# A change to a kernel

A Trainium2 kernel in Tile for eight cores. Each change is traced through the code before it is run; then its result is given, and at the end why.

## The inputs

From the reference program:

~~~python
D_MODEL = 1024
BATCH = 1
SEQ = 2048
DEPTH = 1
CHUNK = 64
Q_BLOCK = 128
MEM_LEN = 256
EPS = 1e-6
MLA_HEADS = 4
MLA_Q_RANK = 256
MLA_KV_RANK = 128
MLA_NOPE = 64
MLA_ROPE = 32
MLA_V = 128
ROPE_THETA = 10000.0
FOX_HEADS = 4
FOX_DIM = 64
CHK_HEADS = 4
CHK_DIM = 64
CHK_LEFT = 8
BAND = (CHK_LEFT + 1) * CHUNK
REL_MAX = 128
REL_SIZE = (CHUNK - 1) + REL_MAX + 1
A_WIDTH = MLA_HEADS * MLA_V
B_WIDTH = FOX_HEADS * FOX_DIM
C_WIDTH = CHK_HEADS * CHK_DIM
MIX_WIDTH = A_WIDTH + B_WIDTH + C_WIDTH
IN_SIZES = (MLA_Q_RANK, MLA_KV_RANK, MLA_ROPE,
            B_WIDTH, B_WIDTH, B_WIDTH, FOX_HEADS,
            C_WIDTH, C_WIDTH, C_WIDTH)
IN_WIDTH = sum(IN_SIZES)
IN_SPLIT_POINTS = tuple(int(v) for v in np.cumsum(IN_SIZES)[:-1])
CROSS_HEADS = 4
CROSS_DIM = 128
CROSS_WIDTH = CROSS_HEADS * CROSS_DIM
FFN_HIDDEN = ((-(-(8 * D_MODEL) // 3) + 255) // 256) * 256
kernel_name = 'hybrid_mla_fox_chunkrel_block'
_drawn_inputs = setup_float32
def setup_float32(seed: int = 0) -> dict:
    key = jax.random.key(0)
    ks = jax.random.split(key, 24)
    def nrm(k, shape, fan_in):
        return jax.random.normal(k, shape, jnp.float32) * (fan_in ** -0.5)
    def gain(k, shape):
        return 1.0 + 0.05 * jax.random.normal(k, shape, jnp.float32)
    L = DEPTH
    return {
        'x': jax.random.normal(ks[0], (BATCH, SEQ, D_MODEL), jnp.float32),
        'mem': jax.random.normal(ks[1], (BATCH, MEM_LEN, D_MODEL), jnp.float32),
        'norm_mix': gain(ks[2], (L, D_MODEL)),
        'w_in': nrm(ks[3], (L, D_MODEL, IN_WIDTH), D_MODEL),
        'q_norm': gain(ks[4], (L, MLA_Q_RANK)),
        'w_uq': nrm(ks[5], (L, MLA_Q_RANK, MLA_HEADS * (MLA_NOPE + MLA_ROPE)), MLA_Q_RANK),
        'kv_norm': gain(ks[6], (L, MLA_KV_RANK)),
        'w_ukv': nrm(ks[7], (L, MLA_KV_RANK, MLA_HEADS * (MLA_NOPE + MLA_V)), MLA_KV_RANK),
        'f_bias': jax.random.uniform(ks[8], (L, FOX_HEADS), jnp.float32, minval=1.0, maxval=4.0),
        'rel_bias': 0.3 * jax.random.normal(ks[9], (L, CHK_HEADS, REL_SIZE), jnp.float32),
        'out_norm': gain(ks[10], (L, MIX_WIDTH)),
        'w_o': nrm(ks[11], (L, MIX_WIDTH, D_MODEL), MIX_WIDTH),
        'norm_cross': gain(ks[12], (L, D_MODEL)),
        'norm_mem': gain(ks[13], (L, D_MODEL)),
        'w_cq': nrm(ks[14], (L, D_MODEL, CROSS_WIDTH), D_MODEL),
        'w_ckv': nrm(ks[15], (L, D_MODEL, 2 * CROSS_WIDTH), D_MODEL),
        'w_co': nrm(ks[16], (L, CROSS_WIDTH, D_MODEL), CROSS_WIDTH),
        'norm_ffn': gain(ks[17], (L, D_MODEL)),
        'w_gu': nrm(ks[18], (L, D_MODEL, 2 * FFN_HIDDEN), D_MODEL),
        'w_down': nrm(ks[19], (L, FFN_HIDDEN, D_MODEL), FFN_HIDDEN),
        'final_norm': gain(ks[20], (D_MODEL,)),
    }
def setup_float32(seed=0):
    import zlib
    import numpy as np
    out = dict(_drawn_inputs(seed))
    spreads = {}
    factors = {'norm_cross': 8.0, 'norm_mem': 8.0, 'norm_ffn': 8.0}
    for name, (base, spread) in spreads.items():
        noise = np.random.default_rng([zlib.crc32(name.encode()), seed]).standard_normal(out[name].shape)
        drawn = base * np.exp(spread * noise) if base else spread * noise
        out[name] = jnp.asarray(drawn.astype(out[name].dtype))
    for name, factor in factors.items():
        out[name] = (out[name] * factor).astype(out[name].dtype)
    return out
def setup_inputs():
    return {k: jnp.asarray(v).astype(jnp.bfloat16) for k, v in setup_float32(0).items()}
~~~

## The kernel

This version passes the check below. Parts that the changes do not touch are left out, as marked.

~~~python
from contextlib import ExitStack
import ml_dtypes
import numpy as np
import concourse.bass as bass
from concourse import mybir
F16, BF, F32 = mybir.dt.float16, mybir.dt.bfloat16, mybir.dt.float32
ACT = mybir.ActivationFunctionType
OP = mybir.AluOpType
AX = mybir.AxisListType.X
GROUPS = [list(range(8))]
EPS = 1e-6
NEG = -1.0e30
S = 2048
D = 1024
# ... lines 15 to 17 left out
G_MIX, G_CROSS, G_MEM, G_FFN, G_OUT, G_Q, G_KV, G_N = 0, 8, 16, 24, 32, 40, 42, 43
# ... lines 19 to 21 left out
def _constants():
# ... lines 23 to 41 left out
    masks = np.concatenate(
# ... lines 43 to 47 left out
    rope = np.stack([np.concatenate([c, c]), np.concatenate([-s, s])], axis=1).astype(np.float32)
    eye = np.eye(128, dtype=np.float16)
    cst = np.concatenate([eye, eye[:, ::-1]], axis=1)
    tri = (k <= q).astype(np.float32)
    return masks, np.ascontiguousarray(rope), np.ascontiguousarray(cst), tri
def kernel(tc, ins, outs):
# ... lines 54 to 56 left out
    masks_d = nc.inline_tensor(masks_np, name="masks_c")
    rope_d = nc.inline_tensor(rope_np, name="rope_c")
    cst_d = nc.inline_tensor(cst_np, name="cst_c")
    tri_d = nc.inline_tensor(tri_np, name="tri_c")
# ... lines 61 to 63 left out
    sel_d = nc.inline_tensor(sel_np, name="sel_c")
    ext_d = nc.dram_tensor("ext_scratch", [1024], BF)
    nc.scalar.preload_act_table_set("natural_log_exp_and_others")
    es = ExitStack()
    psum = es.enter_context(tc.psum_pool(name="psum", bufs=1))
    per = es.enter_context(tc.sbuf_pool(name="per", bufs=1, side="left"))
    turn = [0]
    def pa(name):
        return psum.tile([128, 1024], F32, name=name, tag="a", bufs=2)
    def pbank(name, tag):
        return psum.tile([128, 512], F32, name=name, tag=tag, bufs=2)
    def pb(name):
        turn[0] += 1
        return pbank(name, "bc"[turn[0] % 2])
    def pt(name):
        turn[0] += 1
        return psum.tile([128, 8, 128], F16, name=name, tag="bc"[turn[0] % 2], bufs=2)
# ... lines 81 to 162 stand in the diff
        act(ss[:], ss[:], ACT.Exp, scale=-0.5)
    def rms_block(src, dst, junk, on_act=True):
        ss = stat.tile([128, 1], F32, name="ss", bufs=4)
        if on_act:
            act(junk, src, ACT.Square, accum_out=ss[:])
        else:
# ... lines 169 to 186 stand in the diff
    w_cq = wp.tile([128, 8, 512], BF, name="w_cq")
# ... lines 188 to 197 stand in the diff
    junk = ep.tile([128, D], BF, name="junk")
    junk2 = ep.tile([128, D], BF, name="junk2")
    hn = ep.tile([128, 2, D], F16, name="hn", tag="hn")
# ... lines 201 to 216 stand in the diff
            mm(lat[:, t * 256 : t * 256 + 256], w_in[:, k, t * 128 : t * 128 + 128], hT[:, k, :], start=(first and t == 0), stop=last, skip_group_check=True)
        mm(lkf[:, 0:256], w_in[:, k, 256:384], hT[:, k, :], start=first, stop=last, skip_group_check=True)
# ... lines 219 to 225 stand in the diff
                hT[:, k, :],
                start=(first and t % 2 == 0),
# ... lines 228 to 233 stand in the diff
    uqr = ep.tile([128, 8, 32], BF, name="uqr")
    uqv = w_uq[:].rearrange("p k (h n) -> p (k h) n", h=4)
    pool.tensor_copy(uqr[:, :, 0:16], uqv[:, :, 80:96])
    pool.tensor_copy(uqr[:, :, 16:32], uqv[:, :, 64:80])
    ukn = ep.tile([128, 4, 64], BF, name="ukn")
    pool.tensor_copy(ukn[:], w_ukv[:, :, 0:64])
    mn = ep.tile([128, 2, D], F16, name="mn", tag="hn")
    for b in range(2):
        rms_block(mem_t[:, b, :], mn[:, b, :], (junk, junk2)[b][:], on_act=(b == 0))
    pool.tensor_tensor(
        strip[:], strip[:], masks[:, 512:1280].rearrange("k (u q) -> k u q", u=6), OP.add
    )
    lsq = ep.tile([128, 3, 256], BF, name="lsq")
    act(lsq[:, 0:2], lat[:].rearrange("p (t n) -> p t n", t=2), ACT.Square)
    act(lsq[:, 2], lkf[:, 0:256], ACT.Square)
    z = ep.tile([128, 2, 4], F32, name="z")
    dve.tensor_tensor(
        z[:], lkf[:, 256:264].rearrange("t (b h) -> t b h", b=2), fb[:].unsqueeze(1).to_broadcast([128, 2, 4]), OP.add
# ... lines 252 to 287 stand in the diff
    mm(lss[:, 0:256], o256[:], lsq[:, 1, :], start=False, stop=True)
    mm(lss[:, 256:512], o128[:], lsq[:, 2, :], start=True, stop=True)
    lr = ep.tile([128, 512], F32, name="lr")
    act(lr[:], lss[:], ACT.Ln, bias=eps[:])
    act(lr[:], lr[:], ACT.Exp, scale=-0.5)
    cn = ep.tile([128, 3, 256], F16, name="cn")
    for t in range(3):
        dve.scalar_tensor_tensor(
            cn[:, t, :], (lat[:, t * 256 : t * 256 + 256] if t < 2 else lkf[:, 0:256]), g[:, G_Q + t : G_Q + t + 1],
            lr[:, (t // 2) * 256 : (t // 2) * 256 + 256], OP.mult, OP.mult,
        )
    za = ep.tile([128, 2, 4], F32, name="za")
    act(za[:], z[:], ACT.Abs)
    act(za[:], za[:], ACT.Exp, scale=-1.0)
    act(za[:], za[:], ACT.Ln, bias=one[:])
    dve.tensor_scalar(z[:], z[:], 0.0, None, OP.min)
    dve.tensor_tensor(z[:], z[:], za[:], OP.subtract)
# ... lines 305 to 326 stand in the diff
    ur = pa("ur")
    for h in range(4):
        for k in range(2):
            mm(uq[0:96, h * 256 : h * 256 + 256], w_uq[:, k, h * 96 : h * 96 + 96], cn[:, k, :], start=(k == 0), stop=(k == 1))
    for h in range(4):
        for k in range(2):
            mm(ur[64:96, h * 256 : h * 256 + 256], uqr[:, k * 4 + h, :], cn[:, k, :], start=(k == 0), stop=(k == 1))
    for gp in range(2):
        kn = pb("kn")
        mm(kn[:, 0:256], ukn[:, 2 * gp : 2 * gp + 2, :].rearrange("p h n -> p (h n)"), cn[:, 2, :], start=True, stop=True)
        for zz in range(2):
            h = 2 * gp + zz
            nc.scalar.copy(
                sm[0:64, 2 * h : 2 * h + 2, 128:384],
                kn[zz * 64 : zz * 64 + 64, 0:256].unsqueeze(1).to_broadcast([64, 2, 256]),
            )
    nc.scalar.copy(sm[0:64, :, 0:128], uq[0:64, :].rearrange("d (s t) -> d s t", s=8))
    qt = ep.tile([128, 4, 256], F32, name="qt")
    q2 = ep.tile([128, 4, 256], F32, name="q2")
    dve.tensor_tensor(qt[64:96], uq[64:96, :].rearrange("d (h t) -> d h t", h=4), cosb.unsqueeze(1).to_broadcast([32, 4, 256]), OP.mult)
    dve.tensor_tensor(q2[64:96], ur[64:96, :].rearrange("d (h t) -> d h t", h=4), sinb.unsqueeze(1).to_broadcast([32, 4, 256]), OP.mult)
    pool.tensor_tensor(kt[64:96, 0, :], kt[64:96, 0, :], kt[64:96, 1, :], OP.add)
    pool.tensor_copy(sm[64:96, :, 128:384], kt[64:96, 0, :].unsqueeze(1).to_broadcast([32, 8, 256]))
    dve.tensor_tensor(
        sm[64:96, :, 0:128], qt[64:96].rearrange("d h (p t) -> d (h p) t", p=2), q2[64:96].rearrange("d h (p t) -> d (h p) t", p=2), OP.add
    )
    for b in range(2):
# ... lines 354 to 369 stand in the diff
    for b in range(2):
        for k in range(8):
            mm(mkv[:, 256 + b * 128 : 384 + b * 128], mT[:, k, b * 128 : b * 128 + 128], w_ckv[:, k, :], start=(k == 0), stop=(k == 7))
    mk1 = ep.tile([128, 256], F32, name="mk1")
    smk = ep.tile([128, 256], F16, name="smk")
    dve.tensor_scalar(mk1[:], mkv[:, 0:256], sel[:, 0:1], None, OP.mult)
    dve.scalar_tensor_tensor(smk[:], mkv[:, 256:512], sel[:, 1:2], mk1[:], OP.mult, OP.add)
    with tc.collective(replica_groups=GROUPS, shared_outs=[kvr[:]], sems=1) as cc:
        i0 = cc.remote_dma_broadcast_einops(kvr[:], smk[:], remote_sem=cc.sems[0], repeat="R p f -> S p R f")
        cc.wait_inc(cc.sems[0], i0, acquire=[kvr[:]])
    early.close()
    nc.sync.dma_start(out=w_o[:, 0:4, :], in_=ins["w_o"][0, 0:512].rearrange("(k p) n -> p k n", p=128))
    nc.sync.dma_start(out=w_o[0:64, 4:8, :], in_=ins["w_o"][0, 512:768].rearrange("(k p) n -> p k n", p=64))
    nc.sync.dma_start(out=w_o[64:128, 4:8, :], in_=ins["w_o"][0, 768:1024].rearrange("(k p) n -> p k n", p=64))
    nc.sync.dma_start(out=w_cq[:], in_=ins["w_cq"][0].rearrange("(k p) n -> p k n", p=128))
    nc.sync.dma_start(out=w_co[:], in_=ins["w_co"][0].rearrange("(k p) n -> p k n", p=128))
    la = es.enter_context(tc.sbuf_pool(name="late", bufs=1, side="left"))
    x1 = la.tile([128, 2, D], F32, name="x1")
    w_dn = la.tile([128, NF, D], BF, name="w_dn")
    gu = es.enter_context(tc.sbuf_pool(name="gu", bufs=4, side="left"))
    wdn_r = ins["w_down"][0].rearrange("(f p) n -> p f n", p=128)
    wgu_r = ins["w_gu"][0].rearrange("(k p) (s n) -> p k s n", p=128, s=2)
    def load_gu(c):
        wg = gu.tile([128, 8, 2, 256], BF, name="wg")
        for s_ in range(2):
            nc.sync.dma_start(out=wg[:, :, s_, :], in_=wgu_r[:, :, s_, c * 256 : c * 256 + 256])
        return wg
    wgs = [load_gu(c) for c in range(4)]
    for lo in range(0, NF, 4):
# ... lines 399 to 411 left out
    def max_tile(kd, qv, kv, i, r0, n, mx, slot, bias):
        def run():
            t = pbank("mxs", "c")
            mm(t[:, 0 : n * 256], qv[0:kd, i, :], kv[0:kd, r0 : r0 + n, :], start=True, stop=True)
            for c, (lh, rh) in enumerate(bias):
                if lh is not None:
                    mm(t[:, c * 128 : c * 128 + 128], lh, rh, start=False, stop=True, skip_group_check=True)
            dve.tensor_reduce(mx[:, i, slot : slot + 1], t[:, 0 : n * 256], AX, OP.max)
        return run
    def causal_max(kd, qv, kv, mask, mx):
        steps = []
        for i in range(8):
            for r0 in range(0, i + 1, 2):
                n = min(2, i + 1 - r0)
                bias = []
                if r0 + n == i + 1:
                    bias = [(None, None)] * (2 * n - 2) + [(mask[:, 0, :], ident), (mask[:, 1, :], ident)]
                steps.append(max_tile(kd, qv, kv, i, r0, n, mx, r0 // 2, bias))
        return steps
    def causal_main(kd, qv, kv, mask, scale, pv, finish):
        steps = []
        for hf in range(2):
            na = 4 * hf + 4
            hold = {}
            for a in range(na):
                i0 = max(a, 4 * hf)
                n = 4 * hf + 4 - i0
                off = (i0 - 4 * hf) * 128
                def scores(a=a, i0=i0, n=n, hf=hf, hold=hold):
                    t = pa("st").rearrange("k (j q) -> k j q", j=2)
                    for jj in range(2):
                        mm(t[:, jj, 0 : n * 128], kv[0:kd, a, jj * 128 : jj * 128 + 128], qv[0:kd, i0 : i0 + n, :], start=True, stop=True)
                        if a >= 4 * hf:
                            mm(t[:, jj, 0:128], ident, mask[:, jj, :], start=False, stop=True, skip_group_check=True)
                    p = pp.tile([128, 2, 512], F16, name="p")
                    act(p[:, :, 0 : n * 128], t[:, :, 0 : n * 128], ACT.Exp, scale=scale)
                    hold[a] = p
                def values(a=a, n=n, off=off, na=na, hf=hf, hold=hold):
                    if a == 0:
                        hold["acc"] = [pbank("acc", "b") for _ in pv(0, 0)]
                    p = hold.pop(a)
                    for jj in range(2):
                        for o, lh in zip(hold["acc"], pv(a, jj)):
                            mm(o[:, off : off + n * 128], lh, p[:, jj, 0 : n * 128], start=(a == 0 and jj == 0), stop=(a == na - 1 and jj == 1), skip_group_check=True)
                    if a == na - 1:
                        finish(hf, hold["acc"])
                steps.append((scores, values))
        return steps
    def finish_aug(dst, vlo):
        dlo = 64 - vlo
        def f(hf, acc):
            o = acc[0]
            rec = pp.tile([128, 512], F32, name="rec")
            act(rec[dlo : dlo + 64, :], o[dlo : dlo + 64, :], ACT.Ln)
            act(rec[vlo : vlo + 64, :], rec[dlo : dlo + 64, :], ACT.Exp, scale=-1.0)
            dve.tensor_tensor(
                dst[vlo : vlo + 64, hf * 4 : hf * 4 + 4, :],
                o[vlo : vlo + 64, :].rearrange("d (i t) -> d i t", i=4),
                rec[vlo : vlo + 64, :].rearrange("d (i t) -> d i t", i=4),
                OP.mult,
            )
        return f
    def finish_mla(hf, acc):
        rec = pp.tile([128, 512], F32, name="rec")
        act(rec[:], acc[1][:], ACT.Ln)
        act(rec[:], rec[:], ACT.Exp, scale=-1.0)
        dve.tensor_tensor(
            sy[:, 1, hf * 4 : hf * 4 + 4, :],
            acc[0][:].rearrange("d (i t) -> d i t", i=4),
# ... lines 481 to 488 stand in the diff
    for i in range(8):
        lo = max(0, i - 2)
# ... lines 491 to 501 stand in the diff
    dve.tensor_tensor_scan(inc[:], ones32[:, 0:16], lf[:], 0.0, OP.mult, OP.add)
    dve.tensor_copy(pre[:, 1:16], inc[:, 0:15])
    cps = pbank("cps", "c")
    mm(cps[:, 0:16], tri[:], lf[:], start=True, stop=False)
    mm(cps[:, 0:16], ones32[:], pre[:], start=False, stop=True)
    crow = at.tile([128, 16, 3], F16, name="crow")
    hi32 = at.tile([128, 16], F32, name="hi32")
    dve.memset(crow[:, :, 0:1], 8.0)
    dve.tensor_scalar(crow[:, :, 1], cps[:, 0:16], -1.0, None, OP.mult)
    dve.tensor_copy(hi32[:], crow[:, :, 1])
    dve.tensor_tensor(hi32[:], hi32[:], cps[:, 0:16], OP.add)
    dve.tensor_scalar(crow[:, :, 2], hi32[:], -1.0, None, OP.mult)
    for r in range(0, 8, 2):
# ... lines 515 to 532 stand in the diff
        n = min(3, 8 - a)
        hold = {}
# ... lines 535 to 541 stand in the diff
            hold["p"] = p
        def values():
            if a == 0:
                cacc[0] = pbank("acc", "b")
                cacc[1] = pbank("acc", "b")
            p = hold["p"]
            for jj in range(2):
                for bk in range(2):
                    lo, hi = max(a, 4 * bk), min(a + n, 4 * bk + 4)
                    if lo >= hi:
                        continue
                    mm(
                        cacc[bk][:, (lo - 4 * bk) * 128 : (hi - 4 * bk) * 128],
                        vc[:, 2 * a + jj, :],
                        p[:, jj, (lo - a) * 128 : (hi - a) * 128],
                        start=(jj == 0 and a == (0, 2)[bk]),
                        stop=(jj == 1 and a == (3, 7)[bk]),
                        skip_group_check=True,
                    )
            for bk in range(2):
                if a == (3, 7)[bk]:
                    finish_aug(sy[:, 0], 64)(bk, [cacc[bk]])
        return scores, values
    mxf = at.tile([128, 8, 4], F32, name="mxf")
    dve.memset(mxf[:], NEG)
    mxm = at.tile([128, 8, 4], F32, name="mxm")
    dve.memset(mxm[:], NEG)
    def exchange_y(part):
        with tc.collective(replica_groups=GROUPS, shared_outs=[ry[:, part]], sems=1) as cc:
            i0 = cc.remote_dma_broadcast_einops(ry[:, part], sy[:, part], remote_sem=cc.sems[0], rearrange=A2A)
            cc.wait_inc(cc.sems[0], i0, acquire=[ry[:, part]])
    yn = at.tile([128, 8, 256], F16, name="yn")
    ysq = at.tile([128, 2, 8, 128], BF, name="ysq")
    def norm_y(part, b, on_act):
        src = ry[:, part, b::2, :]
        sq = ysq[:, part, b::2, :]
        if on_act:
            act(sq, src, ACT.Square)
        else:
            dve.tensor_tensor(sq, src, src, OP.mult)
        t = pbank("yss", "c")
        for h in range(4):
            mm(t[:, 0:128], (o512 if part else obd)[:], ysq[:, part, 2 * h + b, :], start=(h == 0), stop=(h == 3))
        yr = at.tile([128, 128], F32, name="yr%d%d" % (part, b))
        act(yr[:], t[:, 0:128], ACT.Ln, bias=eps[:])
        act(yr[:], yr[:], ACT.Exp, scale=-0.5)
        for h in range(4):
            kk = (0 if part else 4) + h
            dve.scalar_tensor_tensor(
                yn[:, kk, b * 128 : b * 128 + 128], ry[:, part, 2 * h + b, :], g[:, G_OUT + kk : G_OUT + kk + 1], yr[:], OP.mult, OP.mult
# ... lines 592 to 607 stand in the diff
    fill[n_f].append(lambda: exchange_y(0))
    fill[n_m - 3].append(lambda: norm_y(0, 0, True))
    fill[n_m - 2].append(lambda: norm_y(0, 1, False))
    steps[0][0]()
    for j in range(n_m):
        if j + 1 < n_m:
            steps[j + 1][0]()
        for f in fill[j]:
            f()
        steps[j][1]()
    exchange_y(1)
    xo = [pa("xo0"), pa("xo1")]
    def proj_o(part, b):
        for h in range(4):
            kk = (0 if part else 4) + h
            for n in range(2):
                mm(
# ... lines 625 to 631 left out
    for b in range(2):
        proj_o(1, b)
        dve.tensor_tensor(x1[:, b, :], xo[b][:], x_t[:, b, :], OP.add)
    at_es.close()
    cr_es = ExitStack()
    cr = cr_es.enter_context(tc.sbuf_pool(name="cross", bufs=1, side="right"))
    cj = [cr.tile([128, D], BF, name="cj%d" % b) for b in range(2)]
    hc = [cr.tile([128, D], F16, name="hc%d" % b) for b in range(2)]
    hcT = cr.tile([128, 8, 256], F16, name="hcT")
    qc = [cr.tile([128, 4, 128], F16, name="qc%d" % b) for b in range(2)]
    pc = [cr.tile([128, 4, 256], F16, name="pc%d" % b) for b in range(2)]
    pT = [cr.tile([128, 8, 128], F16, name="pT%d" % b) for b in range(2)]
    oT = [cr.tile([128, 4, 128], F16, name="oT%d" % b) for b in range(2)]
# ... lines 645 to 651 stand in the diff
            for k in range(8):
                mm(t[:, h * 128 : h * 128 + 128], w_cq[:, k, h * 128 : h * 128 + 128], hcT[:, k, b * 128 : b * 128 + 128], start=(k == 0), stop=(k == 7))
        (nc.scalar.copy if b % 2 else dve.tensor_copy)(qc[b][:], t[:].rearrange("p (h t) -> p h t", h=4))
    for b in range(2):
        t = pa("csc")
        for h in range(4):
            mm(t[:, h * 256 : h * 256 + 256], qc[b][:, h, :], kvr[:, h, :], start=True, stop=True)
        mxx = stat.tile([128, 4], F32, name="mxx")
        dve.tensor_reduce(mxx[:], t[:].rearrange("q (h m) -> q h m", h=4), AX, OP.max, negate=True)
        dve.tensor_scalar(mxx[:], mxx[:], 128.0 ** -0.5, None, OP.mult)
        sums = stat.tile([128, 4], F32, name="sums")
        for h in range(4):
            act(pc[b][:, h, :], t[:, h * 256 : h * 256 + 256], ACT.Exp, bias=mxx[:, h : h + 1], scale=128.0 ** -0.5, accum_out=sums[:, h : h + 1])
        dve.reciprocal(sums[:], sums[:])
        for h in range(4):
            dve.tensor_scalar(pc[b][:, h, :], pc[b][:, h, :], sums[:, h : h + 1], None, OP.mult)
    for b in range(2):
        tp = pt("ctp")
        for hm in range(8):
            nc.tensor.transpose(tp[:, hm, :], pc[b][:, hm // 2, (hm % 2) * 128 : (hm % 2) * 128 + 128], ident)
        dve.tensor_copy(pT[b][:, 0:4], tp[:, 0:4])
        nc.scalar.copy(pT[b][:, 4:8], tp[:, 4:8])
        t = pb("cov")
        for h in range(4):
            for mb in range(2):
                mm(t[:, h * 128 : h * 128 + 128], kvr[:, 4 + h, mb * 128 : mb * 128 + 128], pT[b][:, 2 * h + mb, :], start=(mb == 0), stop=(mb == 1))
        (nc.scalar.copy if b % 2 else dve.tensor_copy)(oT[b][:], t[:].rearrange("p (h t) -> p h t", h=4))
        t = pa("xc")
        for h in range(4):
            for n in range(2):
                mm(t[:, n * 512 : n * 512 + 512], oT[b][:, h, :], w_co[:, h, n * 512 : n * 512 + 512], start=(h == 0), stop=(h == 3))
# ... lines 683 to 689 stand in the diff
    aT = ff.tile([128, NF, 256], BF, name="aT")
    fin = ff.tile([128, D], BF, name="fin")
    pool.dma_start(out=fin[:], in_=ins["final_norm"][:].unsqueeze(0).broadcast_to([128, D]))
    sl = es.enter_context(tc.sbuf_pool(name="sil", bufs=3, side="right"))
    for c in range(NF // 2):
        wg = wgs[c]
        for f2 in range(2):
            f = 2 * c + f2
            t = pb("gup")
            for s_ in range(2):
                for k in range(8):
                    mm(t[:, s_ * 256 : s_ * 256 + 256], wg[:, k, s_, f2 * 128 : f2 * 128 + 128], fT[:, k, :], start=(k == 0), stop=(k == 7))
            si = sl.tile([128, 256], F32, name="si")
            act(si[:], t[:, 0:256], ACT.Silu)
            dve.tensor_tensor(aT[:, f, :], si[:], t[:, 256:512], OP.mult)
        if c + 4 < NF // 2:
            wgs.append(load_gu(c + 4))
    for b in range(2):
        t = pa("dn")
        for f in range(NF):
            for n in range(2):
                mm(t[:, n * 512 : n * 512 + 512], aT[:, f, b * 128 : b * 128 + 128], w_dn[:, f, n * 512 : n * 512 + 512], start=(f == 0), stop=(f == NF - 1))
        nc.vector.tensor_tensor(x1[:, b, :], t[:], x1[:, b, :], OP.add)
        fj = ff.tile([128, D], BF, name="fj%d" % b)
        ss = stat.tile([128, 1], F32, name="fss")
        act(fj[:], x1[:, b, :], ACT.Square, accum_out=ss[:])
        nc.vector.tensor_scalar(ss[:], ss[:], 1.0 / D, EPS, OP.mult, OP.add)
        nc.gpsimd.tensor_tensor(ss[:], ss[:], mhalf[:, 0:1], OP.pow)
        so = ff.tile([128, D], BF, name="so%d" % b)
        nc.vector.scalar_tensor_tensor(so[:], x1[:, b, :], ss[:], fin[:], OP.mult, OP.mult)
        ro = ff.tile([128, 8, D], BF, name="ro%d" % b)
        with tc.collective(replica_groups=GROUPS, shared_outs=[ro[:]], sems=1) as cc:
            i0 = cc.remote_dma_broadcast_einops(ro[:], so[:], remote_sem=cc.sems[0], repeat="R p f -> S p R f")
            cc.wait_inc(cc.sems[0], i0, acquire=[ro[:]])
# ... lines 724 to 726 left out
~~~

## The check

Each version is built for the chip and then run in the instruction-level simulator with its race detector on. The run must end, and the outputs must be finite and agree with the reference within bounds. A version can fail by a data race, a semaphore race, a deadlock, NaN or inf, wrong values, a read of memory that it has not written, or a refusal by the build. The simulator fills memory that was never written with NaN and refuses most reads of bytes that still belong to an earlier tile. Tile gives a tile its slot at its first write; tiles of one tag take their slots in the order in which the code first writes them, while other ready work may be reordered; a deadlock over slots is found when the kernel is built.

## Change 1, to the kernel above

~~~diff
--- before.py
+++ after.py
@@ -81,82 +81,97 @@
     mm = nc.tensor.matmul
     act = nc.scalar.activation
     dve, pool = nc.vector, nc.gpsimd
+    wz = per.tile([128, 512], F16, name="wz")
+    dve.memset(wz[:], 0.0)
+    wps = psum.tile([128, 512], F32, name="wps", tag="b", bufs=2)
+    def busy(n, tile_):
+        for _ in range(n):
+            mm(tile_[:], wz[:, 0:128], wz[:], start=True, stop=True)
+    busy(13, wps)
     x_t = per.tile([128, 2, D], BF, name="x_t")
     xr = ins["x"][0].rearrange("(b p) d -> p b d", p=128)
-    for b in range(2):
-        nc.sync.dma_start(out=x_t[:, b, :], in_=xr[:, b, :])
+    nc.sync.dma_start(out=x_t[:, 0, :], in_=xr[:, 0, :])
     cst = per.tile([128, 256], F16, name="cst")
     nc.scalar.dma_start(out=cst[:], in_=cst_d[:, :])
     ident, flip = cst[:, 0:128], cst[:, 128:256]
-    grow = per.tile([G_N, 128], BF, name="grow")
-    for nm, o in (("norm_mix", G_MIX), ("norm_mem", G_MEM), ("q_norm", G_Q), ("kv_norm", G_KV), ("norm_cross", G_CROSS), ("norm_ffn", G_FFN)):
-        n = ins[nm].shape[1] // 128
-        pool.dma_start(out=grow[o : o + n, :], in_=ins[nm][0].rearrange("(k p) -> k p", p=128))
-    pool.dma_start(out=grow[G_OUT : G_OUT + 4, :], in_=ins["out_norm"][0, 0:512].rearrange("(k p) -> k p", p=128))
-    pool.dma_start(out=grow[G_OUT + 4 : G_OUT + 8, 0:64], in_=ins["out_norm"][0, 512:768].rearrange("(k p) -> k p", p=64))
-    pool.dma_start(out=grow[G_OUT + 4 : G_OUT + 8, 64:128], in_=ins["out_norm"][0, 768:1024].rearrange("(k p) -> k p", p=64))
+    nc.sync.dma_start(out=x_t[:, 1, :], in_=xr[:, 1, :])
+    gmr = per.tile([8, 128], BF, name="gmr")
+    nc.sync.dma_start(out=gmr[:], in_=ins["norm_mix"][0].rearrange("(k p) -> k p", p=128))
     stat = es.enter_context(tc.sbuf_pool(name="stat", bufs=2, side="left"))
     early = ExitStack()
     ep = early.enter_context(tc.sbuf_pool(name="early", bufs=1, side="left"))
     w_in = ep.tile([128, 8, 1956], BF, name="w_in")
     win_r = ins["w_in"][0].rearrange("(k p) n -> p k n", p=128)
-    for k in range(8):
+    for k in range(5):
         nc.sync.dma_start(out=w_in[:, k, :], in_=win_r[:, k, :])
-    mem_t = ep.tile([128, 2, D], BF, name="mem_t")
-    nc.sync.dma_start(out=mem_t[:], in_=ins["mem"][0].rearrange("(b p) d -> p b d", p=128))
+    pid = nc.sync.partition_id()
+    par = pid % 2
+    head = pid // 2
+    for k in range(5, 8):
+        nc.sync.dma_start(out=w_in[:, k, :], in_=win_r[:, k, :])
+    rope = per.tile([128, 2, 256], F32, name="rope")
+    nc.sync.dma_start(out=rope[64:96], in_=rope_d[:, :, bass.ds(pid * 256, 256)])
+    fb = per.tile([128, 4], BF, name="fb")
+    nc.sync.dma_start(out=fb[:], in_=ins["f_bias"][0:1, :].broadcast_to([128, 4]))
+    ext = per.tile([1, 1024], BF, name="ext")
+    nc.sync.dma_start(out=ext[:, 192:384], in_=ins["rel_bias"][0, bass.ds(head, 1), :])
+    grow = per.tile([G_N, 128], BF, name="grow")
+    dve.memset(grow[:], 0.0)
+    for nm, o in (("q_norm", G_Q), ("kv_norm", G_KV), ("norm_mem", G_MEM)):
+        n = ins[nm].shape[1] // 128
+        nc.sync.dma_start(out=grow[o : o + n, :], in_=ins[nm][0].rearrange("(k p) -> k p", p=128))
     w_uq = ep.tile([128, 2, 384], BF, name="w_uq")
     nc.sync.dma_start(out=w_uq[:], in_=ins["w_uq"][0].rearrange("(k p) n -> p k n", p=128))
     w_ukv = ep.tile([128, 4, 192], BF, name="w_ukv")
     nc.sync.dma_start(out=w_ukv[:], in_=ins["w_ukv"][0].rearrange("p (h n) -> p h n", h=4))
+    mem_t = ep.tile([128, 2, D], BF, name="mem_t")
+    nc.sync.dma_start(out=mem_t[:], in_=ins["mem"][0].rearrange("(b p) d -> p b d", p=128))
+    masks = per.tile([128, 1280], BF, name="masks")
+    nc.sync.dma_start(out=masks[:], in_=masks_d[bass.ds(par, 1), :, :].rearrange("o k n -> (o k) n"))
+    m_mla = masks[:, 0:256].rearrange("k (j q) -> k j q", j=2)
+    m_fox = masks[:, 256:512].rearrange("k (j q) -> k j q", j=2)
+    pool.tensor_scalar(ext[:, 192:384], ext[:, 192:384], 8.0, None, OP.mult)
+    pool.tensor_copy(ext[:, 0:192], ext[:, 192:193].to_broadcast([1, 192]))
+    pool.tensor_copy(ext[:, 384:1024], ext[:, 383:384].to_broadcast([1, 640]))
+    nc.sync.dma_start(out=ext_d[:].unsqueeze(0), in_=ext[:])
     w_ckv = ep.tile([128, 8, 128], BF, name="w_ckv")
     nc.sync.dma_start(out=w_ckv[:], in_=ins["w_ckv"][0].rearrange("(k p) n -> p k n", p=128))
+    sel = per.tile([128, 2], F32, name="sel")
+    nc.sync.dma_start(out=sel[:], in_=sel_d[bass.ds(pid, 1), :, :].rearrange("o k n -> (o k) n"))
+    strip = per.tile([128, 6, 128], BF, name="strip")
+    base = ext_d[:]
+    toe = bass.AP(base.tensor, par * 128, [[1, 128], [128, 6], [1, 128]])
+    nc.sync.dma_start(out=strip[:], in_=toe)
+    tri = per.tile([128, 128], F32, name="tri")
+    nc.sync.dma_start(out=tri[:], in_=tri_d[:, :])
+    for nm, o in (("norm_cross", G_CROSS), ("norm_ffn", G_FFN)):
+        n = ins[nm].shape[1] // 128
+        nc.sync.dma_start(out=grow[o : o + n, :], in_=ins[nm][0].rearrange("(k p) -> k p", p=128))
+    nc.sync.dma_start(out=grow[G_OUT : G_OUT + 4, :], in_=ins["out_norm"][0, 0:512].rearrange("(k p) -> k p", p=128))
+    nc.sync.dma_start(out=grow[G_OUT + 4 : G_OUT + 8, 0:64], in_=ins["out_norm"][0, 512:768].rearrange("(k p) -> k p", p=64))
+    nc.sync.dma_start(out=grow[G_OUT + 4 : G_OUT + 8, 64:128], in_=ins["out_norm"][0, 768:1024].rearrange("(k p) -> k p", p=64))
     eps = per.tile([128, 1], F32, name="eps")
     dve.memset(eps[:], EPS)
     one = per.tile([128, 1], F32, name="one")
     dve.memset(one[:], 1.0)
     mhalf = per.tile([128, 2], F32, name="mhalf")
     dve.memset(mhalf[:], -0.5)
-    ones16 = per.tile([128, 128], F16, name="ones16")
-    dve.memset(ones16[:], 1.0)
-    ones32 = per.tile([128, 128], F32, name="ones32")
-    dve.memset(ones32[:], 1.0)
-    o256 = per.tile([128, 128], BF, name="o256")
-    dve.memset(o256[:], 1.0 / 256)
-    o128 = per.tile([128, 128], BF, name="o128")
-    dve.memset(o128[:], 1.0 / 128)
-    o512 = per.tile([128, 128], BF, name="o512")
-    dve.memset(o512[:], 1.0 / 512)
-    obd = per.tile([128, 128], BF, name="obd")
-    dve.memset(obd[:], 0.0)
-    dve.memset(obd[0:64, 0:64], 1.0 / 256)
-    dve.memset(obd[64:128, 64:128], 1.0 / 256)
     identb = per.tile([128, 128], BF, name="identb")
     dve.tensor_copy(identb[:], ident)
-    pid = pool.partition_id()
-    par = pid % 2
-    head = pid // 2
-    fb = per.tile([128, 4], BF, name="fb")
-    pool.dma_start(out=fb[:], in_=ins["f_bias"][0:1, :].broadcast_to([128, 4]))
-    rope = per.tile([128, 2, 256], F32, name="rope")
-    pool.dma_start(out=rope[64:96], in_=rope_d[:, :, bass.ds(pid * 256, 256)])
-    sel = per.tile([128, 2], F32, name="sel")
-    pool.dma_start(out=sel[:], in_=sel_d[bass.ds(pid, 1), :, :].rearrange("o k n -> (o k) n"))
-    masks = per.tile([128, 1280], BF, name="masks")
-    pool.dma_start(out=masks[:], in_=masks_d[bass.ds(par, 1), :, :].rearrange("o k n -> (o k) n"))
-    m_mla = masks[:, 0:256].rearrange("k (j q) -> k j q", j=2)
-    m_fox = masks[:, 256:512].rearrange("k (j q) -> k j q", j=2)
-    tri = per.tile([128, 128], F32, name="tri")
-    pool.dma_start(out=tri[:], in_=tri_d[:, :])
-    ext = per.tile([1, 1024], BF, name="ext")
-    pool.dma_start(out=ext[:, 192:384], in_=ins["rel_bias"][0, bass.ds(head, 1), :])
-    pool.tensor_scalar(ext[:, 192:384], ext[:, 192:384], 8.0, None, OP.mult)
-    pool.tensor_copy(ext[:, 0:192], ext[:, 192:193].to_broadcast([1, 192]))
-    pool.tensor_copy(ext[:, 384:1024], ext[:, 383:384].to_broadcast([1, 640]))
-    pool.dma_start(out=ext_d[:].unsqueeze(0), in_=ext[:])
-    strip = per.tile([128, 6, 128], BF, name="strip")
-    base = ext_d[:]
-    toe = bass.AP(base.tensor, par * 128, [[1, 128], [128, 6], [1, 128]])
-    pool.dma_start(out=strip[:], in_=toe)
+    ones16 = per.tile([128, 128], F16, name="ones16")
+    pool.memset(ones16[:], 1.0)
+    ones32 = per.tile([128, 128], F32, name="ones32")
+    pool.memset(ones32[:], 1.0)
+    o256 = per.tile([128, 128], BF, name="o256")
+    pool.memset(o256[:], 1.0 / 256)
+    o128 = per.tile([128, 128], BF, name="o128")
+    pool.memset(o128[:], 1.0 / 128)
+    o512 = per.tile([128, 128], BF, name="o512")
+    pool.memset(o512[:], 1.0 / 512)
+    obd = per.tile([128, 128], BF, name="obd")
+    pool.memset(obd[:], 0.0)
+    pool.memset(obd[0:64, 0:64], 1.0 / 256)
+    pool.memset(obd[64:128, 64:128], 1.0 / 256)
     g = per.tile([128, G_N], F32, name="g")
     def rstd_of(ss):
         act(ss[:], ss[:], ACT.Ln, bias=eps[:], scale=1.0 / D)
@@ -169,18 +184,18 @@
             dve.scalar_tensor_tensor(junk, src, 1.0, src, OP.mult, OP.mult, accum_out=ss[:])
         rstd_of(ss)
         dve.tensor_scalar(dst, src, ss[:], None, OP.mult)
-    def transpose_block(src, dst, goff, b):
+    def transpose_block(src, dst, gain, b):
         tp = pt("tp")
         for k in range(8):
             nc.tensor.transpose(tp[:, k, :], src[:, k * 128 : (k + 1) * 128], ident)
         dve.tensor_tensor(
             dst[:, 0:5, b * 128 : (b + 1) * 128],
             tp[:, 0:5, :],
-            g[:, goff : goff + 5].unsqueeze(2).to_broadcast([128, 5, 128]),
+            gain[:, 0:5].unsqueeze(2).to_broadcast([128, 5, 128]),
             OP.mult,
         )
         for k in range(5, 8):
-            nc.scalar.mul(dst[:, k, b * 128 : (b + 1) * 128], tp[:, k, :], g[:, goff + k : goff + k + 1])
+            nc.scalar.mul(dst[:, k, b * 128 : (b + 1) * 128], tp[:, k, :], gain[:, k : k + 1])
     wp_es = ExitStack()
     wp = wp_es.enter_context(tc.sbuf_pool(name="wp", bufs=1, side="right"))
     w_o = wp.tile([128, 8, D], BF, name="w_o")
@@ -188,10 +203,20 @@
     w_co = wp.tile([128, 4, D], BF, name="w_co")
     at_es = ExitStack()
     at = at_es.enter_context(tc.sbuf_pool(name="attn", bufs=1, side="right"))
-    ra = at.tile([128, 8, 768], F16, name="ra")
-    rv = at.tile([128, 8, 260], F16, name="rv")
+    rc = at.tile([128, 8, 384], F16, name="rc")
+    rf = at.tile([128, 8, 384], F16, name="rf")
+    rv = [at.tile([128, 8, 132], F16, name="rv%d" % b) for b in range(2)]
     rm = at.tile([128, 8, 384], F16, name="rm")
-    rmv = at.tile([128, 8, 256], F16, name="rmv")
+    rmv = [at.tile([128, 8, 128], F16, name="rmv%d" % b) for b in range(2)]
+    for t, lo in ((rc, 64), (rf, 64), (rm, 96)):
+        pool.memset(t[lo:128], 8.0)
+        pool.memset(t[lo:128, :, 0:128], 0.0)
+    pool.memset(rf[64:67, :, 0:128], 8.0)
+    pool.memset(rf[64:65, :, 0:128], 0.0)
+    vf = at.tile([128, 16, 128], F16, name="vf")
+    vc = at.tile([128, 16, 128], F16, name="vc")
+    pool.memset(vf[:, :, 64:128], 1.0)
+    pool.memset(vc[:, :, 0:64], 1.0)
     sy = at.tile([128, 2, 8, 128], F16, name="sy")
     ry = at.tile([128, 2, 8, 128], F16, name="ry")
     kvr = per.tile([128, 8, 256], F16, name="kvr")
@@ -201,16 +226,18 @@
     rms_block(x_t[:, 0, :], hn[:, 0, :], junk[:])
     rms_block(x_t[:, 1, :], hn[:, 1, :], junk2[:], on_act=False)
     gps = psum.tile([128, 64], BF, name="gps", tag="c", bufs=2)
-    nc.tensor.transpose(gps[:, 0:G_N], grow[:], identb[0:G_N, 0:G_N])
-    dve.tensor_copy(g[:], gps[:, 0:G_N])
+    nc.tensor.transpose(gps[:, 0:8], gmr[:], identb[0:8, 0:8])
+    gm = per.tile([128, 8], F32, name="gm")
+    dve.tensor_copy(gm[:], gps[:, 0:8])
     hT = ep.tile([128, 8, 256], F16, name="hT")
     for b in range(2):
-        transpose_block(hn[:, b, :], hT, G_MIX, b)
+        transpose_block(hn[:, b, :], hT, gm, b)
     krp = pbank("krp", "b")
     lat = pbank("lat", "c")
     lkf = pbank("lkf", "b")
     qk = [pa("qk0"), pa("qk1")]
     starts = (FQ, FQ + 128, FK, FK + 128, CQ, CQ + 128, CK, CK + 128)
+    order = (4, 5, 6, 7, 0, 1, 2, 3)
     for k in range(8):
         first, last = k == 0, k == 7
         for t in range(2):
@@ -219,7 +246,7 @@
         for b in range(2):
             mm(lkf[:, 256 + b * 4 : 260 + b * 4], hT[:, k, b * 128 : b * 128 + 128], w_in[:, k, FL : FL + 4], start=False, stop=last, skip_group_check=True)
         mm(krp[64:96, 0:256], w_in[:, k, 384:416], hT[:, k, :], start=first, stop=last, skip_group_check=True)
-        for t in range(8):
+        for t in order:
             mm(
                 qk[t // 4][:, (t % 4) * 256 : (t % 4 + 1) * 256],
                 w_in[:, k, starts[t] : starts[t] + 128],
@@ -228,6 +255,9 @@
                 stop=last,
                 skip_group_check=True,
             )
+    gps2 = psum.tile([128, 64], BF, name="gps2", tag="c", bufs=2)
+    nc.tensor.transpose(gps2[:, 0:G_N], grow[:], identb[0:G_N, 0:G_N])
+    dve.tensor_copy(g[:], gps2[:, 0:G_N])
     wrot = ep.tile([128, 8, 32], BF, name="wrot")
     pool.tensor_copy(wrot[:, :, 0:16], w_in[:, :, 400:416])
     pool.tensor_copy(wrot[:, :, 16:32], w_in[:, :, 384:400])
@@ -252,36 +282,34 @@
     )
     for k in range(8):
         mm(krp[64:96, 256:512], wrot[:, k, :], hT[:, k, :], start=False, stop=(k == 7), skip_group_check=True)
-    sa = ep.tile([128, 8, 768], F16, name="sa")
-    sv = ep.tile([128, 8, 260], F16, name="sv")
+    sc = ep.tile([128, 8, 384], F16, name="sc")
+    sf = ep.tile([128, 8, 384], F16, name="sf")
+    sv = [ep.tile([128, 8, 132], F16, name="sv%d" % b) for b in range(2)]
     def evac_v(b, v):
+        cp = (nc.scalar.copy, dve.tensor_copy)[b]
         for br in range(2):
             src = v[:, br * 256 : br * 256 + 256].rearrange("t (h d) -> t h d", h=4)
-            o = br * 128 + b * 64
-            for p in range(2):
-                (dve.tensor_copy if p else nc.scalar.copy)(sv[:, p::2, o : o + 64], src)
+            cp(
+                sv[b][:, :, br * 64 : br * 64 + 64].rearrange("t (h p) d -> t h p d", p=2),
+                src.unsqueeze(2).to_broadcast([128, 4, 2, 64]),
+            )
     def proj_v(b, v):
         for k in range(8):
             lh = hT[:, k, b * 128 : (b + 1) * 128]
             mm(v[:, 0:256], lh, w_in[:, k, FV : FV + 256], start=(k == 0), stop=(k == 7), skip_group_check=True)
             mm(v[:, 256:512], lh, w_in[:, k, CV : CV + 256], start=False, stop=(k == 7), skip_group_check=True)
-    def evac_qk(br):
+    def evac_qk(br, dst, cp):
         for hp in range(2):
             for zz in range(2):
                 h = 2 * hp + zz
                 src = qk[br][zz * 64 : zz * 64 + 64, hp * 256 : hp * 256 + 256]
-                dve.tensor_copy(
-                    sa[0:64, 2 * h : 2 * h + 2, br * 128 : br * 128 + 128], src.rearrange("d (p t) -> d p t", p=2)
-                )
+                cp(dst[0:64, 2 * h : 2 * h + 2, 0:128], src.rearrange("d (p t) -> d p t", p=2))
                 src = qk[br][zz * 64 : zz * 64 + 64, 512 + hp * 256 : 512 + hp * 256 + 256]
-                nc.scalar.copy(
-                    sa[0:64, 2 * h : 2 * h + 2, 256 + br * 256 : 512 + br * 256],
-                    src.unsqueeze(1).to_broadcast([64, 2, 256]),
-                )
+                cp(dst[0:64, 2 * h : 2 * h + 2, 128:384], src.unsqueeze(1).to_broadcast([64, 2, 256]))
     kt = ep.tile([128, 2, 256], F32, name="kt")
     v0 = pbank("v0", "c")
     proj_v(0, v0)
-    evac_qk(0)
+    evac_qk(1, sc, dve.tensor_copy)
     dve.tensor_tensor(kt[64:96], krp[64:96, :].rearrange("d (r t) -> d r t", r=2), rope[64:96], OP.mult)
     lss = pbank("lss", "b")
     mm(lss[:, 0:256], o256[:], lsq[:, 0, :], start=True, stop=False)
@@ -305,22 +333,24 @@
     zhi = ep.tile([128, 2, 4], F16, name="zhi")
     dve.tensor_copy(zhi[:], z[:])
     dve.tensor_tensor(z[:], z[:], zhi[:], OP.subtract)
-    for p in range(2):
-        dve.tensor_copy(sv[:, p::2, 256:258], zhi[:].rearrange("t b h -> t h b"))
-        dve.tensor_copy(sv[:, p::2, 258:260], z[:].rearrange("t b h -> t h b"))
     v1 = pbank("v1", "c")
     proj_v(1, v1)
-    evac_qk(1)
+    evac_qk(0, sf, nc.scalar.copy)
     evac_v(0, v0)
     evac_v(1, v1)
+    for b in range(2):
+        cp = (nc.scalar.copy, dve.tensor_copy)[b]
+        for w, src in ((0, zhi), (2, z)):
+            cp(sv[b][:, :, 128 + w : 129 + w].rearrange("t (h p) o -> t h p o", p=2), src[:, b, :].unsqueeze(2).unsqueeze(3).to_broadcast([128, 4, 2, 1]))
     A2A = "R P S F -> S P R F"
-    with tc.collective(replica_groups=GROUPS, shared_outs=[ra[0:64], rv[:]], sems=2) as cc:
-        i0 = cc.remote_dma_broadcast_einops(ra[0:64], sa[0:64], remote_sem=cc.sems[0], rearrange=A2A)
-        i1 = cc.remote_dma_broadcast_einops(rv[:], sv[:], remote_sem=cc.sems[1], rearrange=A2A)
-        cc.wait_inc(cc.sems[0], i0, acquire=[ra[0:64]])
-        cc.wait_inc(cc.sems[1], i1, acquire=[rv[:]])
+    def all_to_all(pairs):
+        with tc.collective(replica_groups=GROUPS, shared_outs=[d for d, _ in pairs], sems=len(pairs)) as cc:
+            inc_ = [cc.remote_dma_broadcast_einops(d, s_, remote_sem=cc.sems[j], rearrange=A2A) for j, (d, s_) in enumerate(pairs)]
+            for j, (d, _) in enumerate(pairs):
+                cc.wait_inc(cc.sems[j], inc_[j], acquire=[d])
+    all_to_all([(rc[0:64], sc[0:64]), (rf[0:64], sf[0:64]), (rv[0][:], sv[0][:]), (rv[1][:], sv[1][:])])
     sm = ep.tile([128, 8, 384], F16, name="sm")
-    smv = ep.tile([128, 8, 256], F16, name="smv")
+    smv = [ep.tile([128, 8, 128], F16, name="smv%d" % b) for b in range(2)]
     cosb = rope[64:96, 0, :]
     sinb = rope[64:96, 1, :]
     uq = pa("uq")
@@ -354,16 +384,13 @@
         mv = pb("mv")
         mm(mv[:], cn[:, 2, b * 128 : b * 128 + 128], w_ukv[:, :, 64:192], start=True, stop=True)
         src = mv[:].rearrange("t (h d) -> t h d", h=4)
-        for p in range(2):
-            (dve.tensor_copy if p else nc.scalar.copy)(smv[:, p::2, b * 128 : b * 128 + 128], src)
-    with tc.collective(replica_groups=GROUPS, shared_outs=[rm[0:96], rmv[:]], sems=2) as cc:
-        i0 = cc.remote_dma_broadcast_einops(rm[0:96], sm[0:96], remote_sem=cc.sems[0], rearrange=A2A)
-        i1 = cc.remote_dma_broadcast_einops(rmv[:], smv[:], remote_sem=cc.sems[1], rearrange=A2A)
-        cc.wait_inc(cc.sems[0], i0, acquire=[rm[0:96]])
-        cc.wait_inc(cc.sems[1], i1, acquire=[rmv[:]])
+        (nc.scalar.copy, dve.tensor_copy)[b](
+            smv[b][:].rearrange("t (h p) d -> t h p d", p=2), src.unsqueeze(2).to_broadcast([128, 4, 2, 128])
+        )
+    all_to_all([(rm[0:96], sm[0:96]), (rmv[0][:], smv[0][:]), (rmv[1][:], smv[1][:])])
     mT = ep.tile([128, 8, 256], F16, name="mT")
     for b in range(2):
-        transpose_block(mn[:, b, :], mT, G_MEM, b)
+        transpose_block(mn[:, b, :], mT, g[:, G_MEM : G_MEM + 8], b)
     mkv = pb("mkv")
     for k in range(8):
         mm(mkv[:, 0:256], w_ckv[:, k, :], mT[:, k, :], start=(k == 0), stop=(k == 7))
@@ -481,8 +508,8 @@
             rec[:].rearrange("d (i t) -> d i t", i=4),
             OP.mult,
         )
-    cqv, ckv = ra[:, :, 128:256], ra[:, :, 512:768]
-    fqv, fkv = ra[:, :, 0:128], ra[:, :, 256:512]
+    cqv, ckv = rc[:, :, 0:128], rc[:, :, 128:384]
+    fqv, fkv = rf[:, :, 0:128], rf[:, :, 128:384]
     mqv, mkv_ = rm[:, :, 0:128], rm[:, :, 128:384]
     mxc = at.tile([128, 8, 2], F32, name="mxc")
     dve.memset(mxc[:], NEG)
@@ -491,11 +518,11 @@
         for s_, r0 in enumerate(range(lo, i + 1, 2)):
             n = min(2, i + 1 - r0)
             bias = [(strip[:, 2 * i + 1 - (2 * r0 + j), :], flip) for j in range(2 * n)]
-            max_tile(64, cqv, ckv, i, r0, n, mxc, s_, bias)()
-    dve.memset(ra[64:65, :, 512:768], 8.0)
+            max_tile(128, cqv, ckv, i, r0, n, mxc, s_, bias)()
     shift_rows(cqv, 64, mxc, "c")
     lf = at.tile([128, 16], F32, name="lf")
-    dve.tensor_tensor(lf[:].rearrange("t (r b) -> t r b", b=2), rv[:, :, 256:258], rv[:, :, 258:260], OP.add)
+    for b in range(2):
+        dve.tensor_tensor(lf[:, b::2], rv[b][:, :, 128], rv[b][:, :, 130], OP.add)
     inc = at.tile([128, 16], F32, name="inc")
     pre = at.tile([128, 16], F32, name="pre")
     dve.memset(pre[:], 0.0)
@@ -515,18 +542,11 @@
         t = pbank("crt", "c")
         for j in range(4):
             mm(t[64:67, j * 128 : j * 128 + 128], crow[:, 2 * r + j, :], ident, start=True, stop=True)
-        nc.scalar.copy(ra[64:67, r : r + 2, 256:512], t[64:67, :].rearrange("o (r t) -> o r t", r=2))
-    dve.memset(ra[64:67, :, 0:128], 8.0)
-    dve.memset(ra[64:65, :, 0:128], 0.0)
-    dve.memset(rm[96:97, :, 128:384], 8.0)
-    vf = at.tile([128, 16, 128], F16, name="vf")
-    vc = at.tile([128, 16, 128], F16, name="vc")
-    pool.memset(vf[:, :, 64:128], 1.0)
-    pool.memset(vc[:, :, 0:64], 1.0)
-    for b in range(2):
-        pool.tensor_copy(vc[:, b::2, 64:128], rv[:, :, 128 + b * 64 : 192 + b * 64])
-    for b in range(2):
-        pool.tensor_copy(vf[:, b::2, 0:64], rv[:, :, b * 64 : b * 64 + 64])
+        nc.scalar.copy(rf[64:67, r : r + 2, 128:384], t[64:67, :].rearrange("o (r t) -> o r t", r=2))
+    for b in range(2):
+        pool.tensor_copy(vc[:, b::2, 64:128], rv[b][:, :, 64:128])
+    for b in range(2):
+        pool.tensor_copy(vf[:, b::2, 0:64], rv[b][:, :, 0:64])
     strip_v = strip[:].rearrange("k (t w) q -> k w t q", w=2)
     cacc = {}
     def chunk_step(a):
@@ -535,7 +555,7 @@
         def scores():
             t = pa("st").rearrange("k (j q) -> k j q", j=2)
             for jj in range(2):
-                mm(t[:, jj, 0 : n * 128], ckv[0:65, a, jj * 128 : jj * 128 + 128], cqv[0:65, a : a + n, :], start=True, stop=False)
+                mm(t[:, jj, 0 : n * 128], ckv[:, a, jj * 128 : jj * 128 + 128], cqv[:, a : a + n, :], start=True, stop=False)
                 mm(t[:, jj, 0 : n * 128], flip, strip_v[:, 1 - jj, 0:n, :], start=False, stop=True)
             p = pp.tile([128, 2, 512], F16, name="p")
             act(p[:, :, 0 : n * 128], t[:, :, 0 : n * 128], ACT.Exp, scale=0.125)
@@ -592,16 +612,16 @@
             )
     steps = [chunk_step(a) for a in range(8)]
     n_c = len(steps)
-    steps += causal_main(67, fqv, fkv, m_fox, 0.125, lambda a, jj: [vf[:, 2 * a + jj, :]], finish_aug(sy[:, 0], 0))
+    steps += causal_main(128, fqv, fkv, m_fox, 0.125, lambda a, jj: [vf[:, 2 * a + jj, :]], finish_aug(sy[:, 0], 0))
     n_f = len(steps)
-    steps += causal_main(97, mqv, mkv_, m_mla, 96.0 ** -0.5, lambda a, jj: [rmv[:, a, jj * 128 : jj * 128 + 128], ones16[:]], finish_mla)
+    steps += causal_main(128, mqv, mkv_, m_mla, 96.0 ** -0.5, lambda a, jj: [rmv[jj][:, a, :], ones16[:]], finish_mla)
     n_m = len(steps)
     fill = [[] for _ in range(n_m)]
-    fm = causal_max(67, fqv, fkv, m_fox, mxf)
+    fm = causal_max(128, fqv, fkv, m_fox, mxf)
     for j, f in enumerate(fm):
         fill[j * (n_c - 2) // len(fm)].append(f)
     fill[n_c - 2].append(lambda: shift_rows(fqv, 64, mxf, "f"))
-    mmx = causal_max(96, mqv, mkv_, m_mla, mxm)
+    mmx = causal_max(128, mqv, mkv_, m_mla, mxm)
     for j, f in enumerate(mmx):
         fill[n_c - 1 + j * (n_f - n_c - 1) // len(mmx)].append(f)
     fill[n_f - 2].append(lambda: shift_rows(mqv, 96, mxm, "m"))
@@ -645,7 +665,7 @@
     fT = la.tile([128, 8, 256], F16, name="fT")
     for b in range(2):
         rms_block(x1[:, b, :], hc[b][:], cj[b][:])
-        transpose_block(hc[b], hcT, G_CROSS, b)
+        transpose_block(hc[b], hcT, g[:, G_CROSS : G_CROSS + 8], b)
     for b in range(2):
         t = pb("qcp")
         for h in range(4):
@@ -683,7 +703,7 @@
         dve.tensor_tensor(x1[:, b, :], t[:], x1[:, b, :], OP.add)
         rms_block(x1[:, b, :], hc[b][:], cj[b][:])
     for b in range(2):
-        transpose_block(hc[b], fT, G_FFN, b)
+        transpose_block(hc[b], fT, g[:, G_FFN : G_FFN + 8], b)
     cr_es.close()
     wp_es.close()
     ff = es.enter_context(tc.sbuf_pool(name="ffn", bufs=1, side="right"))
~~~

### Trace

1. Hunk by hunk.
 - Prologue: `wz`, `wps` (PSUM tag "b"), `busy(13, wps)`; loads move from the Pool queue to SP; `gmr` is split from `grow`; `partition_id` moves to SP; memsets move from DVE to Pool.
 - `transpose_block` takes a gain operand instead of an offset.
 - `ra` becomes `rc` and `rf`; `rv` and `rmv` become pairs; pad rows are memset; `vf`/`vc` move up.
 - `gps` transposes 8 columns into `gm`; a new `gps2` (tag "c") fills `g`; `qk` order changes.
 - `sa` becomes `sc`/`sf`; `sv` becomes two tiles of width 132; `evac_v` and `evac_qk` change.
 - Gate columns are written per `b`; `all_to_all` sends four pairs, later three with `smv`.
 - Attention reads `rc`, `rf`, `rv[b]`, `rmv[jj]`, with contraction 128.

2. PSUM tag "b": does `wps` block anything? Its 13 matmuls each have `start=True, stop=True` on a 2 KiB bank and depend only on `dve.memset(wz[:], 0.0)`. Nothing reads it, so its slot frees after the thirteenth. The following "b" tiles are the second `tp`, `krp`, `lkf`. Closed.

3. PSUM tag "c": order is `gps`, first `tp`, `lat`, `gps2`, `v0`, `v1`. At `gps2`, `gps` and `tp` have readers that finish before or during the `hT` construction, so one slot is free beside `lat`. `gps2` is released by `dve.tensor_copy(g[:], gps2[:, 0:G_N])`. `v0` takes that slot. `v1` can take `lat`'s slot once `cn` has released it, which needs `g`, `lr` and `lss`. `lss` takes `krp`'s "b" slot after the `kt` multiply, whose matmuls precede it on PE. No cycle appears.

4. Gains: `gm` comes from `gmr[8,128]` with `identb[0:8, 0:8]`, output BF as the input, which suits a transpose. `grow` rows 0 to 7 no longer get `norm_mix`; `dve.memset(grow[:], 0.0)` covers them before the transpose. Rows 8 to 42 are loaded: MEM 16-23, CROSS 8-15, FFN 24-31, OUT 32-39, Q 40-41, KV 42. `g[:, G_MEM : G_MEM + 8]` and the others match the old offsets. All sound.

5. SP loads with run-time offsets: `pid`, `par`, `head` are now made by `nc.sync`, and every DMA using them is on `nc.sync`. Would a load cast? The Trainium skill's DMA page reserves a cast for the GpSimd queue. `rope`, `tri` are float32 into F32; `cst` is float16. The construction of `masks_np` and `sel_np` is left out, so their dtypes cannot be checked here. `ext_d` is written, then read through `toe` on one queue; queue order alone would not order those, and Tile must carry the edge on that DRAM tensor. The printed lines do not show a missing edge. The SP store of `ext` waits for three Pool ops, which wait only for an earlier SP load.

6. Pad rows. `rc`: q rows 64-127 become 0, k rows 8. In the maximum with kd=128 the added product is 0·8 = 0; afterwards `shift_rows(cqv, 64, ...)` sets row 64, so only that row contributes, matching the old `ckv[0:65]`. `rf`: q row 64 is 0, rows 65-66 are 8, rows 67-127 are 0; k rows 64-66 come from `crow` through `rf[64:67, r : r + 2, 128:384]`, the rest stay 8. `rm`: rows 96-127 get q 0 and k 8; row 96 gets its shift after `mmx`. Starts are 64 and 96. No row entering a 128-deep matmul is unwritten. Arithmetic is unchanged.

7. q/k layout. `evac_qk(1, sc, ...)` reads `qk[1]`, holding C; `evac_qk(0, sf, ...)` reads F. h=0 writes slots 0-1, h=3 writes 6-7, q in 0:128, k in 128:384; readers agree. `order` keeps each bank's even t before its odd t, so the starting matmul still leads in each bank: 4,5 then 6,7, then 0,1, then 2,3.

8. Values. `evac_v` writes `sv[b][:, :, 0:64]` for br=0 and `64:128` for br=1, with destination slot 2h+p and a broadcast over p. `vf` reads 0:64 and `vc` reads 64:128. `rmv[jj][:, a, :]` matches `smv[b]`, 128 wide and fully written.

9. Gate columns. Question: are all 132 columns of `sv[b]` written before the send? The loop is `for w, src in ((0, zhi), (2, z))` with destination `sv[b][:, :, 128 + w : 129 + w]`. For b=0, w=0: column 128, eight slots. For b=0, w=2: column 130. For b=1 the same two in the other tile. So columns 129 and 131 of each tile have no writer: `evac_v` ends at 128, and there is no memset of `sv`. The old code filled 256:258 and 258:260, leaving no gap in its 260 columns.

10. Who reads those columns? `all_to_all([... (rv[0][:], sv[0][:]), (rv[1][:], sv[1][:])])` sends the whole tiles. Each of eight slots carries 132 F16 per partition, two of them never written; per partition that is 16 elements per tile. On the receiving side, `lf` reads `rv[b][:, :, 128]` and `rv[b][:, :, 130]` only, so no output depends on the gap. The numbers would come out right, yet the transfer's source includes bytes never written, and the check names such a read a failure.

11. Remaining places. `lf[:, b::2]` is [128,8], column 2r+b, matching `tri` and `inc`. The broadcast `src[:, b, :].unsqueeze(2).unsqueeze(3)` is [128,4,2,1], same as the destination. Pool memsets touch SBUF only. Semaphores per exchange rise to four, one per transfer, each with its own wait. SBUF growth is about 1.5 KiB (`wz` 1024 bytes, `gmr` 256, small others); the total cannot be formed from printed lines.

12. Weighing. Slots, padding and layouts trace clean. One certain defect on every schedule is the send of `sv[b][:]` with columns 129 and 131 unwritten. The harm is confined to unread columns, so a simulator that lets a plain transfer carry its NaN fill would pass this version. Taken by the check's own wording, the expected first failure is a read of unwritten memory at the first exchange.

Verdict before the run: it reads memory that it has not written, or goes out of bounds (chance of passing: 42 in 100).

### Result

The version read memory that it had not written, or went out of bounds.

~~~text
concourse.bass_interp.WorkerFailure: Worker process crashed during simulation: 5 (exit code 1), 7 (exit code 1)
Worker 5 raised RuntimeError: Attempt to read data for sbuf tensor sv0_430 (id: 66) accessed memory that's partially uninitialized
(The other workers' errors are in this exception's `raised`, and on stderr.)
~~~

## Trying a fix

Steps 9 and 10 found this fault. The message, from worker 5 (7 crashed too), names sv0_430, id 66: tile `sv[0]`, whose columns 129 and 131 are unwritten when sent. `sv[1]` has the same gap, and one loop line serves both.

~~~diff
--- before.py
+++ after.py
@@ -342,5 +342,5 @@
         cp = (nc.scalar.copy, dve.tensor_copy)[b]
         for w, src in ((0, zhi), (2, z)):
-            cp(sv[b][:, :, 128 + w : 129 + w].rearrange("t (h p) o -> t h p o", p=2), src[:, b, :].unsqueeze(2).unsqueeze(3).to_broadcast([128, 4, 2, 1]))
+            cp(sv[b][:, :, 128 + w : 130 + w].rearrange("t (h p) o -> t h p o", p=2), src[:, b, :].unsqueeze(2).unsqueeze(3).to_broadcast([128, 4, 2, 2]))
     A2A = "R P S F -> S P R F"
     def all_to_all(pairs):
~~~

Each copy now fills two columns: 128 and 129 from `zhi`, 130 and 131 from `z`. With `evac_v` on 0 to 127, all 132 columns are written in both tiles, and `lf` still reads 128 and 130. The four-dimensional shape matches that in `evac_v`, and no space or semaphore is added. The other sent tiles are filled. What remains is a fault that the early crash hid, in a later exchange or the attention. Chance of passing: 88 in 100.

The patched version passed the check.

The run confirms that the widened gate copies close the gap in both `sv` tiles and that no hidden fault trips the check; the patched version was not run on a chip. The patch cures the fault and adds no order. It gives up nothing of the change, but columns 129 and 131 carry duplicates that the send reads but no computation uses, so on a chip the patch changes no result. A memset of `sv[b][:, :, 128:132]` before the gate copies would fill them too; that was not run.

## Why change 1 failed

The deciding rule comes from the check and the message: a plain transfer of a whole tile reads every byte of it, and such a read of unwritten bytes fails. Before the change each gate write was two columns wide, one for each row block. The split by `b` made it one wide but kept the step of 2 in `w`. On a chip the gap would only carry stale bytes: `lf`, `vf` and `vc` never read them. That is settled by the code, not run.

The trace in hindsight. The forecast was right, by the real cause. Step 9 decided it by running the gate loop; step 10 followed the gap into the send and rightly found that `lf` never uses it. The result settles the doubt in step 12, whether a plain transfer might carry the fill unnoticed: it is refused. Step 5 left the dtypes of the masks and `sel_np` to unprinted lines and the order of `ext_d` to Tile; the patched version keeps those lines, and its pass shows that neither trips the check. One count in step 11 is false: semaphores rise from two to four only in the first exchange, while the second, with three pairs, has three. Nothing in the forecast rests on it.

To carry over. When a packed exchange tile is split or its column layout is changed, list every column of the new shape against its writers before the whole tile is sent, even for columns that the receiver never uses.
